# A change to a kernel

A Trainium2 kernel in Tile. Each change is traced through the code before it is run; then its result is given, and at the end why.

## The inputs

From the reference program:

~~~python
D_MODEL = 1024
BATCH = 1
SEQ = 512
DEPTH = 2
GRID_W = 64
CTX_LEN = 256
N_MIXERS = 2
N_HEADS = 16
HEAD_DIM = D_MODEL // N_HEADS
NA_KH = 8
NA_KW = 16
NA_QCB = NA_KW
NA_KCB = 2 * NA_KW
WA_KV_HEADS = 4
WA_GROUPS = N_HEADS // WA_KV_HEADS
WA_WINDOW = 128
WA_BLOCK = 128
D_FF = 2816
FFN_RES = 0.5
ROPE_BASE = 10000.0
N_MOD = 9
ALPHA = (2 * DEPTH) ** 0.25
BETA = (8 * DEPTH) ** -0.25
LN_EPS = 1e-5
NEG_INF = -1e30
N_NA_LAYERS = (DEPTH + 1) // 2
N_WA_LAYERS = DEPTH // 2
kernel_name = "hybrid_natten_swa_macaron_deepnorm"
_drawn_inputs = setup_inputs
def setup_inputs(seed: int = 0) -> dict:
    key = jax.random.key(seed)
    ks = jax.random.split(key, 16)
    f32 = jnp.float32
    dq = N_HEADS * HEAD_DIM
    dkv = WA_KV_HEADS * HEAD_DIM
    def nrm(k, shape, s):
        return jax.random.normal(k, shape, f32) * s
    return {
        "x": nrm(ks[0], (BATCH, SEQ, D_MODEL), 1.0),
        "c": nrm(ks[1], (BATCH, D_MODEL), 1.0),
        "ctx": nrm(ks[2], (BATCH, CTX_LEN, D_MODEL), 1.0),
        "c_ctx": nrm(ks[3], (D_MODEL,), 1.0),
        "w_mod": nrm(ks[4], (DEPTH, D_MODEL, N_MOD * D_MODEL), 0.5 * D_MODEL ** -0.5),
        "b_mod": nrm(ks[5], (DEPTH, N_MOD * D_MODEL), 0.02),
        "ln_g": 1.0 + nrm(ks[6], (DEPTH, 3, D_MODEL), 0.02),
        "ln_b": nrm(ks[7], (DEPTH, 3, D_MODEL), 0.02),
        "ffn_w_in": nrm(ks[8], (DEPTH, 2, D_MODEL, 2 * D_FF), D_MODEL ** -0.5),
        "ffn_w_out": nrm(ks[9], (DEPTH, 2, D_FF, D_MODEL), BETA * D_FF ** -0.5),
        "na_w_qkv": nrm(ks[10], (N_NA_LAYERS, D_MODEL, 3 * dq), D_MODEL ** -0.5),
        "na_w_o": nrm(ks[11], (N_NA_LAYERS, dq, D_MODEL), BETA * dq ** -0.5),
        "na_rpb": nrm(ks[12], (N_NA_LAYERS, N_HEADS, 2 * NA_KH - 1, 2 * NA_KW - 1), 0.1),
        "wa_w_qkv": nrm(ks[13], (N_WA_LAYERS, D_MODEL, dq + 2 * dkv), D_MODEL ** -0.5),
        "wa_w_o": nrm(ks[14], (N_WA_LAYERS, dq, D_MODEL), BETA * dq ** -0.5),
        "wa_sinks": nrm(ks[15], (N_WA_LAYERS, N_HEADS), 0.5),
    }
def setup_inputs(seed=0):
    import zlib
    import numpy as np
    out = dict(_drawn_inputs(seed))
    spreads = {}
    factors = {'ctx': 165.672, 'b_mod': 8.0, 'na_rpb': 58.878, 'wa_sinks': 178.929, 'c_ctx': 3.771}
    for name, (base, spread) in spreads.items():
        noise = np.random.default_rng([zlib.crc32(name.encode()), seed]).standard_normal(out[name].shape)
        drawn = base * np.exp(spread * noise) if base else spread * noise
        out[name] = __import__('jax').numpy.asarray(drawn.astype(out[name].dtype))
    for name, factor in factors.items():
        out[name] = (out[name] * factor).astype(out[name].dtype)
    return out
~~~

## The kernel

This version passes the check below. Parts that the changes do not touch are left out, as marked.

~~~python
import math
from contextlib import ExitStack
import concourse.bass as bass
import concourse.tile as tile
from concourse import mybir
from concourse._compat import with_exitstack
F32 = mybir.dt.float32
F32R = mybir.dt.float32r
BF16 = mybir.dt.bfloat16
I32 = mybir.dt.int32
AF = mybir.ActivationFunctionType
ALU = mybir.AluOpType
AX = mybir.AxisListType
PSUM = bass.MemoryType.PSUM
DRAM = bass.MemoryType.DRAM
P = 128
D = 1024
DT = D // P
NL = 512
NC = 256
NT = NL + NC
FF = 2816
NF = FF // P
NCH = NF // 2
EPS = 1e-5
ALPHA = 4.0 ** 0.25
BIG = 1e30
NH = 16
SLABS = 12
RW = 63
@with_exitstack
def hybrid_kernel(ctx: ExitStack, tc: tile.TileContext, h0, cc, crow, wmod, wmodt, bmod, lnp, wst,
                  rpbp, nmask, sinks, ropec, rmat, ident, wmask, out):
    nc = tc.nc
    cp = ctx.enter_context(tc.tile_pool(name="cp", bufs=1))
    rp = ctx.enter_context(tc.tile_pool(name="rp", bufs=1))
    wp = ctx.enter_context(tc.tile_pool(name="wp", bufs=1))
    tp = ctx.enter_context(tc.tile_pool(name="tp", bufs=1))
    pp = ctx.enter_context(tc.tile_pool(name="pp", bufs=1, space=PSUM))
    dp = ctx.enter_context(tc.tile_pool(name="dp", bufs=1, space=DRAM))
    banks = {"mm": 2, "s": 2, "c": 2, "t": 1, "o": 1}
    def bank(tag, nm):
        return pp.tile([P, 512], F32, tag=tag, name=nm, bufs=banks[tag])
    def t2(nm, tag="t2"):
        return tp.tile([P, 512], F32, tag=tag, name=nm, bufs={"t2": 6, "ln": 2, "sl": 2}[tag])
    c_sb = cp.tile([P, DT, 32], F32, name="c_sb")
    nc.sync.dma_start(c_sb[:], cc[:])
    idn = cp.tile([P, P], F32, name="idn")
    nc.scalar.dma_start(idn[:], ident[:])
    sel = cp.tile([P, 2], F32, name="sel")
    nc.vector.tensor_reduce(out=sel[:], in_=idn[:].rearrange("p (j s) -> p s j", j=4)[:, 0:2, :], axis=AX.X, op=ALU.add)
    bmod_sb = cp.tile([P, 2, 72], F32, name="bmod_sb")
    nc.scalar.dma_start(bmod_sb[:], bmod[:])
    lnp_sb = cp.tile([P, 2, 6, DT], F32, name="lnp_sb")
    nmask_sb = cp.tile([P, 3, 32], F32, name="nmask_sb")
    nsink = cp.tile([P, NH], F32, name="nsink")
    rm_sb = cp.tile([P, P], F32, name="rm_sb")
    onesd = cp.tile([P, P], F32, name="onesd")
    nc.vector.memset(onesd[:], 1.0 / D)
    zero = cp.tile([P, 4], F32, name="zero")
    nc.vector.memset(zero[:], 0.0)
    mod = [cp.tile([P, 72, 2], F32, name=f"mod{i}") for i in range(2)]
    nc.scalar.activation(c_sb[:], c_sb[:], AF.Silu)
    z = [rp.tile([P, NT], F32, name=f"z{d}") for d in range(DT)]
    zl = [t[:, 0:NL] for t in z]
    zspare = rp.tile([P, NL], F32, name="zspare")
    uh = [rp.tile([P, NT], F32R, name=f"uh{d}") for d in range(DT)]
    ul = [rp.tile([P, NT], F32R, name=f"ul{d}") for d in range(DT)]
    def zt(d, c0, c1):
        return zl[d][:, c0:c1] if c1 <= NL else z[d][:, c0:c1]
    wpos, loaded = [0], [None]
    def wunit(slabs=False, again=None):
        i = wpos[0] if again is None else again
        if again is None:
            wpos[0] += 1
        hs, ls = [], []
        for q in range(4):
            nm = f"{i}_{q}" + ("" if again is None else "b")
            raw = wp.tile([P, 512], F32, tag="wr", name=f"wr{nm}", bufs=3)
            loaded[0] = nc.sync.dma_start(raw[:], wst[i, :, q * 512:(q + 1) * 512])
            if slabs:
                hi, lo = [sp.tile([P, 512], F32R, tag="slab", name=f"w{x}{nm}", bufs=SLABS) for x in "hl"]
            else:
                hi, lo = [wp.tile([P, 512], F32R, tag=f"w{x}", name=f"w{x}{nm}", bufs=9) for x in "hl"]
            nc.scalar.copy(hi[:], raw[:])
            nc.gpsimd.tensor_tensor(out=lo[:], in0=raw[:], in1=hi[:].bitcast(F32), op=ALU.subtract)
            hs.append(hi)
            ls.append(lo)
        return hs, ls
    def kw(w, k, c0, c1):
        return [t[k // 2][:, k % 2 * 256 + c0:k % 2 * 256 + c1] for t in w]
    def rw(w, i, c0, c1):
        return [t[c0 // 256][:, i * 256 + c0 % 256:i * 256 + c0 % 256 + c1 - c0] for t in w]
    def mm3(ps, a, b, first, last):
        nc.tensor.matmul(ps, a[0], b[0], start=first, stop=False)
        nc.tensor.matmul(ps, a[0], b[1], start=False, stop=False)
        nc.tensor.matmul(ps, a[1], b[0], start=False, stop=last)
    def mmk(ps, w, m0, c0, c1):
        for k in range(DT):
            mm3(ps, kw(w, k, m0, m0 + P), [t[k][:, c0:c1] for t in (uh, ul)], k == 0, k == DT - 1)
    def gemv(layer, ch, pieces, tag):
        nm = f"{layer}_{ch}"
        ps = bank(tag, f"gm{nm}")
        kt = 0
        for t in pieces:
            for j in range(t.shape[1]):
                q = kt % 4
                nc.tensor.matmul(ps[32 * q:32 * q + 32, :], c_sb[:, kt, :], t[:, j, :], start=kt < 4, stop=kt >= 4,
                                 tile_position=(0, 32 * q))
                kt += 1
        ev = t2(f"gev{nm}")
        nc.scalar.copy(ev[:], ps[:])
        pt = bank(tag, f"gt{nm}")
        for j in range(4):
            nc.tensor.matmul(pt[:, 2 * j:2 * j + 2], ev[:, j * P:(j + 1) * P], sel[:], start=True, stop=True)
        for a in range(2):
            t = ch * 2 + 8 * a if ch < 4 else ch * 4 + 2 * a
            nc.vector.tensor_tensor(out=mod[layer][:, t:t + 2, :], in0=pt[:, 4 * a:4 * a + 4].rearrange("p (t s) -> p t s", s=2),
                                    in1=bmod_sb[:, layer, t:t + 2, None].broadcast_to([P, 2, 2]), op=ALU.add)
    def gemv_bg(layer, ch):
        pieces = []
        for q in range(8):
            t = sp.tile([P, 1, 512], F32, tag="slab", name=f"wm{layer}_{ch}_{q}", bufs=SLABS)
            nc.sync.dma_start(t[:], wmod[ch, q // 4, :, q % 4:q % 4 + 1, :])
            pieces.append(t)
        gemv(layer, ch, pieces, "o")
    bg, last, last_exp = [], [None], [None]
    def gemv_dve(layer, t0, t1):
        cb = []
        def start():
            for i in range(4):
                t = sp.tile([P, 512], F32, tag="slab", name=f"cb{layer}_{t0}_{i}", bufs=SLABS)
                nc.sync.dma_start(t[:], crow[i // 2, i % 2:i % 2 + 1, :].broadcast_to([P, 512]))
                behind(nc.scalar.activation(t[:], t[:], AF.Silu), last_exp[0])
                cb.append(t)
        def products(acc, t, half):
            w = sp.tile([P, 512], F32, tag="slab", name=f"wt{layer}_{t}_{half}", bufs=SLABS)
            nc.sync.dma_start(w[:], wmodt[layer, t, half])
            for st in range(2):
                for q in range(2):
                    junk = t2(f"jk{layer}_{t}_{half}_{st}_{q}", "ln")
                    x = nc.vector.tensor_tensor_reduce(out=junk[:, 0:256], in0=w[:, q * 256:q * 256 + 256],
                                                   in1=cb[2 * st + half][:, q * 256:q * 256 + 256], scale=1.0, scalar=0.0,
                                                   op0=ALU.mult, op1=ALU.add,
                                                   accum_out=acc[:, st, 2 * half + q:2 * half + q + 1])
                    behind(x, last[0])
                    yield
        def steps():
            start()
            for t in range(t0, t1):
                acc = tp.tile([P, 2, 4], F32, tag="gacc", name=f"ga{layer}_{t}", bufs=4)
                for half in range(2):
                    yield from products(acc, t, half)
                nc.vector.tensor_tensor(out=acc[:, :, 0:2], in0=acc[:, :, 0:2], in1=acc[:, :, 2:4], op=ALU.add)
                nc.vector.tensor_tensor(out=acc[:, :, 0:1], in0=acc[:, :, 0:1], in1=acc[:, :, 1:2], op=ALU.add)
                nc.vector.tensor_scalar(out=mod[layer][:, t, :], in0=acc[:, :, 0], scalar1=bmod_sb[:, layer, t:t + 1],
                                        scalar2=None, op0=ALU.add)
        bg.append((8 * (t1 - t0), steps()))
    def tick(n=1):
        for _ in range(n):
            if not bg:
                return
            if next(bg[0][1], "end") == "end":
                bg.pop(0)
    def mvec(layer, m):
        return mod[layer][:, m * 8:m * 8 + 8, :]
    def derive(layer, ln, mlayer, m, q=None):
        nm = f"{layer}_{ln}_{mlayer}_{m}_{q}"
        sl = slice(0, DT) if q is None else slice(q * 2, q * 2 + 2)
        n = sl.stop - sl.start
        sc = cp.tile([P, n, 2], F32, name=f"sc{nm}")
# ... lines 172 to 174 left out
        bi = cp.tile([P, n, 2], F32, name=f"bi{nm}")
# ... lines 176 to 180 left out
        ag = cp.tile([P, DT], F32, name=f"ag{nm}")
        ab = cp.tile([P, DT], F32, name=f"ab{nm}")
# ... lines 183 to 185 left out
    def gate(layer, m, w):
        gt = cp.tile([P, DT, 2], F32, name=f"gt{layer}_{m}")
        nc.vector.tensor_scalar(out=gt[:], in0=mvec(layer, m), scalar1=w, scalar2=None, op0=ALU.mult)
        return gt
    def rows(t):
        return t.rearrange("p (c r) -> p r c", r=8)
    def rowm(t):
        return t.rearrange("p (r c) -> p r c", c=64)
    def mod_out(nm, d, c0, c1, st, prm, rm=False, dd=None):
        sc, bi, ag, ab = prm
        dd = d if dd is None else dd
        n = c1 - c0
        zs = zt(d, c0, c1)
        s1, s2 = sc[:, dd, st:st + 1], bi[:, dd, st:st + 1]
        if nm == "in":
            uf = t2(f"uf{nm}_{d}", "ln" if d < 3 else "t2")
        elif nm == "l0_1":
            uf = gp.tile([P, 256], F32, tag="gs", name=f"uf{nm}_{d}", bufs=6)
        elif n <= 256:
            uf = sp.tile([P, 256], F32, tag="v", name=f"uf{nm}_{d}", bufs=9)
        else:
            uf = sp.tile([P, 512], F32, tag="slab", name=f"uf{nm}_{d}", bufs=SLABS)
        uo, uv, lo, zv = uh[d][:, c0:c1], uf[:, :n], ul[d][:, c0:c1], zs
        if rm:
            uo, uv, lo, zv = rowm(uo), rows(uv), rowm(lo), rows(zs)
        nc.scalar.activation(uf[:, :n], zs, AF.Identity, scale=s1, bias=s2)
        if d in (1, 2, 4, 5, 7):
            hi = nc.scalar.activation(uo, zv, AF.Identity, scale=s1, bias=s2)
        else:
            hi = nc.vector.tensor_scalar(out=uo, in0=zv, scalar1=s1, scalar2=s2, op0=ALU.mult, op1=ALU.add)
        return hi, nc.vector.tensor_tensor(out=lo, in0=uv, in1=uo.bitcast(F32), op=ALU.subtract)
    def keep(d, c0, c1, prm, rm=False):
        zs = zt(d, c0, c1)
        if rm:
            room = zspare[:] if d == 0 else z[d - 1][:, 0:NL]
            nc.gpsimd.tensor_scalar(out=rowm(room), in0=rows(zs), scalar1=prm[2][:, d:d + 1], scalar2=prm[3][:, d:d + 1],
                                    op0=ALU.mult, op1=ALU.add)
            zl[d] = room
        elif prm[2] is None:
            nc.gpsimd.tensor_scalar(out=zs, in0=zs, scalar1=ALPHA, scalar2=0.0, op0=ALU.mult, op1=ALU.add)
        else:
            nc.gpsimd.tensor_scalar(out=zs, in0=zs, scalar1=prm[2][:, d:d + 1], scalar2=prm[3][:, d:d + 1],
                                    op0=ALU.mult, op1=ALU.add)
    def behind(x, y):
        if y is not None and x.ins.engine == y.ins.engine:
            tc.add_manual_dep(x.ins, y.ins.name, mybir.DependencyInfo(
                mybir.DependencyClass.NoSync, mybir.DependencyReason.DATA), reason="order")
    def add(eng, out, a, b):
        eng.tensor_tensor(out=out, in0=a, in1=b, op=ALU.add)
    def rstd(nm, ve, n):
        y, t = [tp.tile([P, 4], F32, tag=x, name=f"{x}{nm}", bufs=2)[:, :n] for x in "yt"]
        nc.vector.tensor_scalar(out=y.bitcast(I32), in0=ve.bitcast(I32), scalar1=-0.5, scalar2=float(0x5F3759DF),
                                op0=ALU.mult, op1=ALU.add)
        for _ in range(3):
            nc.vector.scalar_tensor_tensor(out=t, in0=y, scalar=-0.5, in1=y, op0=ALU.mult, op1=ALU.mult)
            nc.vector.tensor_tensor(out=t, in0=t, in1=ve, op=ALU.mult)
            nc.vector.scalar_tensor_tensor(out=y, in0=t, scalar=1.5, in1=y, op0=ALU.add, op1=ALU.mult)
        return y
    def center(d, c0, c1, pm):
        zs = zt(d, c0, c1)
        nc.vector.tensor_tensor(out=zs, in0=zs, in1=pm, op=ALU.subtract)
        return zs
    def total(nm, n, src, split):
        accs = [t2(f"{nm}_{i}")[:, :n] for i in range(2)]
        for eng, acc, d0, d1 in ((nc.gpsimd, accs[0], 0, split), (nc.vector, accs[1], split, DT)):
            a = src(d0, acc)
            for d in range(d0 + 1, d1):
                if d == DT - 1:
                    add(eng, acc, a, accs[0])
                add(eng, acc, a, src(d, None))
                a = acc
        return accs[1]
    def mean(nm, c0, c1, tag):
        acc = total(f"as{nm}", c1 - c0, lambda d, acc: zt(d, c0, c1), 4)
        pm = bank(tag, f"pm{nm}")[:, :c1 - c0]
        nc.tensor.matmul(pm, onesd[:], acc, start=True, stop=True)
        return pm
    def spread(nm, y, n, tag):
        pr = bank(tag, f"pr{nm}")
        for j in range(n // P):
            x = nc.tensor.matmul(pr[:, j * P:(j + 1) * P], y[:, j:j + 1].broadcast_to([P, P]), idn[:], start=True, stop=True)
        return pr[:, :n], x
    def layer_norm_pe(nm, c0, c1, tags):
# ... lines 269 to 273 left out
        pv = bank(tags[1], f"pv{nm}")
# ... lines 275 to 282 left out
        ve = tp.tile([P, 4], F32, tag="ve", name=f"ve{nm}", bufs=2)[:, :nj]
        nc.vector.tensor_scalar(out=ve, in0=pv[:, :nj], scalar1=EPS, scalar2=None, op0=ALU.add)
        pr, _ = spread(nm, rstd(nm, ve, nj), n, tags[2])
        def norm(d):
            return nc.vector.tensor_tensor(out=zt(d, c0, c1), in0=zt(d, c0, c1), in1=pr, op=ALU.mult)
        return norm
    prev_ln, kept = [None], []
    def layer_norm(nm, c0, c1, tag):
        n = c1 - c0
        nj = n // P
        pm = mean(nm, c0, c1, tag)
        def square(d, acc):
            zs = center(d, c0, c1, pm)
            sq = acc if acc is not None else t2(f"sq{nm}_{d}", "ln")[:, :n]
            nc.scalar.activation(sq, zs, AF.Square)
            return sq
        acc = total(f"aq{nm}", n, square, 3)
        pv = bank(tag, f"pv{nm}")
# ... lines 301 to 303 left out
        ve = tp.tile([P, 4], F32, tag="ve", name=f"ve{nm}", bufs=2)[:, :nj]
        nc.vector.tensor_scalar(out=ve, in0=pv[:, :nj], scalar1=EPS, scalar2=None, op0=ALU.add)
        pr, prev_ln[0] = spread(nm, rstd(nm, ve, nj), n, tag)
        def norm(d):
            return nc.vector.tensor_tensor(out=zt(d, c0, c1), in0=zt(d, c0, c1), in1=pr, op=ALU.mult)
        return norm
    def ln_mod(nm, c0, c1, st, prm, rm, tag):
        norm = layer_norm(nm, c0, c1, tag)
        done = []
        for d in range(DT):
            x = norm(d)
            if d >= 2:
                behind(x, done[d - 2][0])
            if d >= 3:
                behind(x, done[d - 3][1])
            done.append(mod_out(nm, d, c0, c1, st, prm, rm))
        kept.append(lambda: [keep(d, c0, c1, prm, rm) for d in range(DT)])
    def flush():
        while kept:
            kept.pop(0)()
    def accumulate(pd, d, c0, c1, st, gt):
        last[0] = nc.vector.scalar_tensor_tensor(out=zt(d, c0, c1), in0=pd, scalar=gt[:, d, st:st + 1], in1=zt(d, c0, c1),
                                       op0=ALU.mult, op1=ALU.add)
    def ffn(nm, groups, gt, mid, post, units=(), opened={}, head=None, apart=None):
        units = list(units)
        head = head or groups
        def unit(slabs=False):
            return units.pop(0) if units else wunit(slabs)
        def av(w, f, g, gh, gl, ps=None):
            c0, c1, st = g
            n = c1 - c0
            if ps:
                pa, pv = ps
            else:
                pa = bank("mm", f"pa{nm}_{f}_{c0}")
                mmk(pa[:, :n], w, 0, c0, c1)
                pv = bank("c", f"pv{nm}_{f}_{c0}")
                mmk(pv[:, :n], w, P, c0, c1)
            sl = t2(f"sl{nm}_{f}_{c0}", "sl")
            nc.scalar.activation(sl[:, :n], pa[:, :n], AF.Silu)
            nc.vector.tensor_tensor(out=sl[:, :n], in0=pv[:, :n], in1=sl[:, :n], op=ALU.mult)
            nc.scalar.copy(gh[:, c0:c1], sl[:, :n])
            nc.vector.tensor_tensor(out=gl[:, c0:c1], in0=sl[:, :n], in1=gh[:, c0:c1].bitcast(F32), op=ALU.subtract)
        def down(w, ci, gs, g, ticks):
            c0, c1, st = g
            for d in range(DT):
                pd = bank("sst"[d % 3], f"pd{nm}_{ci}_{c0}_{d}")[:, :c1 - c0]
                for i in range(2):
                    mm3(pd, rw(w, i, d * P, (d + 1) * P), [t[:, c0:c1] for t in gs[i]], i == 0, i == 1)
                accumulate(pd, d, c0, c1, st, gts[0])
                if ticks:
                    tick(rate)
        gts = []
        if mid is not None:
            mid()
        gts.append(gt())
        rate = -(-sum(n for n, _ in bg) // (20 * (NCH - 3)))
        for ci in list(range(NCH)) + [("r", NCH - 2)]:
            r = isinstance(ci, tuple)
            i0 = wpos[0]
            late = ci == NCH - 2
            if late:
                again = i0
            w = [wunit(again=again + i) if r else unit(ci == NCH - 1 and i == 2) for i in range(3)]
            cn = f"r{ci[1]}" if r else f"{ci}"
            gs = [[gp.tile([P, NT], F32R, tag="gs", name=f"g{x}{nm}_{cn}_{i}", bufs=6) for x in "hl"] for i in range(2)]
            def avs(*todo):
                for g, i in todo:
                    if ci and ci != NCH - 1 and not r:
                        tick(rate)
                    av(w[i], f"{cn}_{i}", g, *gs[i], opened.get((i, g)) if ci == 0 else None)
            def dn(g):
                down(w[2], cn, gs, g, not r and 0 < ci < NCH - 1)
            if mid is not None and ci == 1:
                bias_tables()
            a, b = groups
            if r:
                avs((b, 0), (b, 1))
                dn(b)
                post(1)
            elif late:
                avs((a, 0), (a, 1))
                dn(a)
            elif ci == NCH - 1:
                avs((a, 0), (a, 1))
                dn(a)
# ... lines 390 to 392 left out
            elif ci == 0 and apart:
                apart()
                avs((head[0], 0), (head[0], 1))
                dn(head[0])
                w[0:2] = [wunit(again=i0 + i) for i in range(2)]
                avs(*[(g, i) for g in head[1:] for i in range(2)])
                for g in head[1:]:
                    dn(g)
            else:
                avs(*([(g, i) for g in head for i in range(2)] if ci == 0 else [(a, 0), (b, 0), (a, 1), (b, 1)]))
                dn(a)
                dn(b)
    def wo_pairs(nm, w, os, groups, gt, tags, base=0):
        for c0, c1, st in groups:
            for d in range(DT):
                pd = bank(tags[d % len(tags)], f"po{nm}_{c0}_{d}")[:, :c1 - c0]
                for i in range(2):
                    mm3(pd, rw(w, i, d * P, (d + 1) * P), [t[:, c0 - base:c1 - base] for t in os[i]], i == 0, i == 1)
                accumulate(pd, d, c0, c1, st, gt)
    evq, trq = [0], [0]
    def evac(out, in_):
        evq[0] += 1
        if evq[0] % 2:
            nc.scalar.copy(out, in_)
        else:
            nc.vector.tensor_copy(out, in_)
    def slab(nm):
        return sp.tile([P, NT], F32R, tag="slab", name=nm, bufs=SLABS)
    LOW, HIGH = slice(0, 64), slice(64, 128)
    def stack_q(q0, q1, c0, c1, src, scale):
        for q, hi, lo in ((q0, LOW, HIGH), (q1, HIGH, LOW)):
            nc.scalar.activation(q[hi, c0:c1], src[hi, :], AF.Copy, scale=scale)
            nc.vector.scalar_tensor_tensor(out=q[lo, c0:c1], in0=src[hi, :], scalar=scale, in1=q[hi, c0:c1].bitcast(F32),
                                           op0=ALU.mult, op1=ALU.subtract)
    def stack_k(k0, k1, kl0, kl1, c0, c1, src):
        for k, kl, own, other in ((k0, kl0, LOW, HIGH), (k1, kl1, HIGH, LOW)):
            nc.scalar.copy(k[own, c0:c1], src[own, :])
            nc.scalar.copy(k[other, c0:c1], src[own, :])
            nc.vector.tensor_tensor(out=kl[own, c0:c1], in0=src[own, :], in1=k[own, c0:c1].bitcast(F32), op=ALU.subtract)
            nc.scalar.copy(kl[other, c0:c1], kl[own, c0:c1].bitcast(F32))
    def scores(ps, q, k, kl, qc, kc):
        nc.tensor.matmul(ps, q[:, qc], k[:, kc], start=True, stop=False)
        nc.tensor.matmul(ps, q[:, qc], kl[:, kc], start=False, stop=True)
    def v_tiles(nm, w, js=range(NT // P), tags=("mm",)):
        res = []
        for j in js:
            ps = bank(tags[j % len(tags)], f"v{nm}_{j}")
            for k in range(DT):
                mm3(ps[:, :256], [t[k][:, j * P:(j + 1) * P] for t in (uh, ul)], kw(w, k, 0, 256), k == 0, k == DT - 1)
            vt = vtile(f"vt{nm}_{j}")
            evac(vt[:], ps[:, :256])
            res.append(vt)
        return res
    def vtile(nm):
        return sp.tile([P, 256], F32, tag="v", name=nm, bufs=9)
    def transpose(nm, p, order, tags):
        trq[0] += 1
        pt = bank(tags[trq[0] % len(tags)], f"tp{nm}")
        for j, s in enumerate(order):
            nc.tensor.transpose(pt[:, j * P:(j + 1) * P], p[:, s * P:(s + 1) * P], idn[:])
        n = len(order) * P
        evac(p[:, :n], pt[:, :n])
        return p
    def pv_mm(po, terms):
        for i, t in enumerate(terms):
            for h in range(2):
                nc.tensor.matmul(po[64 * h:64 * h + 64, :], t[h][0], t[h][1], start=i == 0, stop=i == len(terms) - 1)
    def split_o(oh, ol, po):
        nc.scalar.copy(oh, po)
        nc.vector.tensor_tensor(out=ol, in0=po, in1=oh.bitcast(F32), op=ALU.subtract)
    def scale_p(p, r):
        nc.gpsimd.tensor_scalar(out=p, in0=p, scalar1=r, scalar2=0.0, op0=ALU.mult, op1=ALU.add)
    def small(tag, nm):
        return tp.tile([P, 2], F32, tag=tag, name=nm, bufs=4)
    xd = dp.tile([NH, 8, RW, 8], F32, name="xd")
    yd = dp.tile([NH, 8, 16, RW * 8], F32, name="yd")
    def constants():
        for t, src in ((lnp_sb, lnp), (nmask_sb, nmask), (rm_sb, rmat)):
            behind(nc.sync.dma_start(t[:], src[:]), loaded[0])
        nc.sync.dma_start(nsink[:], sinks[:].broadcast_to([P, NH]))
        nc.vector.tensor_scalar(out=nsink[:], in0=nsink[:], scalar1=-1.0, scalar2=None, op0=ALU.mult)
    def bias_tables():
        for r in range(8):
            behind(nc.sync.dma_start(xd[:, r], rpbp[:, :, 7 - r:15 - r]), loaded[0])
        for h in range(NH):
            nc.sync.dma_start(yd[h], xd[h].rearrange("r c e -> r (c e)")[:, None, :].broadcast_to([8, 16, RW * 8]))
    KS = [0, 64, 192, 256]
    def na_mixer(gt, ctx_ln, post):
        def proj(qd):
            i0 = wpos[0]
            ws = [None, None]
            qk = [[slab(f"n{x}{qd}_{pr}") for x in ("q0", "q1", "k0", "k1", "l0", "l1")] for pr in range(2)]
            def half(pr, c0, c1, again=None):
                if ws[pr] is None or again is not None:
                    ws[pr] = wunit(again=again)
                sl = qk[pr]
                tag = "c" if qd == 0 and pr else "mm"
                ps = bank(tag, f"pq{qd}_{pr}_{c0}")[:, :c1 - c0]
                mmk(ps, ws[pr], 0, c0, c1)
                stack_q(*sl[0:2], c0, c1, ps, -0.125)
                ps = bank(tag, f"pk{qd}_{pr}_{c0}")[:, :c1 - c0]
                mmk(ps, ws[pr], P, c0, c1)
                stack_k(*sl[2:6], c0, c1, ps)
# ... lines 496 to 500 left out
                vt = v_tiles(f"n{qd}", wv, range(4), ("mm", "c"))
                half(0, NL, NT, i0)
                half(1, NL, NT, i0 + 1)
                vt += v_tiles(f"n{qd}", wv, range(4, 6), ("mm", "c"))
# ... lines 505 to 516 left out
        def vcols(t, pr, h):
            return t[:, pr * 128 + h * 64:pr * 128 + h * 64 + 64]
        def lat(qd, pr, st, oh, ol, cbs=range(4)):
# ... lines 520 to 522 left out
            for h in range(2):
                hh = qd * 4 + pr * 2 + h
                nb = gp.tile([P, 3, 256], F32, tag="gs", name=f"nb{hh}_{cbs[0]}", bufs=6)
# ... lines 526 to 583 left out
        def o_tiles(qd):
            return [[gp.tile([P, NT], F32R, tag="gs", name=f"o{x}{qd}_{pr}", bufs=6) for x in "hl"] for pr in range(2)]
        st = proj(0)
# ... lines 587 to 597 left out
        def wo2(i):
            wo_pairs(f"n2_{i}", w2, os, g3[i:i + 1], gt, ("c", "mm"))
        def wo3(i):
            wo_pairs(f"n3_{i}", w3, room[i], g3[i:i + 1], gt, ("c", "mm"), g3[i][0])
        def lat3(i, pr):
            lat(3, pr, st, *room[i][pr], range(2 * i, 2 * i + 2))
        def c3(pr):
            cself(3, pr, st, *room[2][pr])
# ... lines 606 to 618 left out
    mkb = cp.tile([P, 2, P], BF16, name="mkb")
    idb = cp.tile([P, P], BF16, name="idb")
    nc.vector.tensor_copy(idb[:], idn[:])
    def wa_mixer(gt, ctx_ln, post):
        rc = []
        for i in range(2):
            t = gp.tile([P, NL], F32, tag="gs", name=f"rc{i}", bufs=6)
# ... lines 626 to 629 left out
        nc.vector.tensor_copy(mkb[:].rearrange("p a b -> p (a b)"), mk[:, 0:256])
        def rope(nm, ps, scale):
            qe = t2(f"qe{nm}")
            nc.scalar.activation(qe[:], ps[:], AF.Copy, scale=scale)
            pr = bank("mm", f"pr{nm}")
            nc.tensor.matmul(pr[:], rm_sb[:], qe[:], start=True, stop=True)
            sn = t2(f"sn{nm}")
            nc.vector.tensor_tensor(out=sn[:], in0=pr[:], in1=rc[1][:], op=ALU.mult)
            nc.gpsimd.tensor_tensor(out=qe[:], in0=qe[:], in1=rc[0][:], op=ALU.mult)
            nc.vector.tensor_tensor(out=sn[:], in0=qe[:], in1=sn[:], op=ALU.add)
            return sn
# ... lines 641 to 649 left out
        def proj(u):
            w = wunit()
            qs = []
            for i in range(2):
                ps = bank("mm", f"wq{u}_{i}")
                mmk(ps[:], w, i * P, 0, NL)
                sl = [slab(f"wq{u}_{i}_{x}") for x in range(2)]
                stack_q(*sl, 0, NL, rope(f"q{u}_{i}", ps, -0.125), 1.0)
                qs.append(sl)
            return qs
# ... lines 660 to 670 left out
            def sink(h):
                return nsink[:, hd + 4 * h:hd + 4 * h + 1]
# ... lines 673 to 730 left out
                def vcols(t, h):
                    return t[:, (kp * 2 + h) * 64:(kp * 2 + h + 1) * 64]
# ... lines 733 to 737 left out
        def o_tiles(u):
            return [[gp.tile([P, NT], F32R, tag="gs", name=f"wo{x}{u}_{i}", bufs=6) for x in "hl"] for i in range(2)]
# ... lines 740 to 755 left out
    g3 = g1 + g2[1:]
    first, opened = [], []
    def open_av():
        for f in range(2):
            opened.append([(bank("mm", f"pa0a_{f}"), bank("c", f"pv0a_{f}"))] +
                          [(bank("s", "pa0a_b"), bank("s", "pv0a_b"))] * (f == 0))
    def step_av(q, f):
        for (c0, c1, _), ps in zip(g2, opened[f]):
            for i in range(2):
                for k in (2 * q, 2 * q + 1):
                    mm3(ps[i][:, :c1 - c0], kw(first[f], k, i * P, i * P + P), [t[k][:, c0:c1] for t in (uh, ul)],
                        k == 0, k == DT - 1)
    with tc.tile_pool(name="pre", bufs=1) as fp:
        open_av()
        for q in range(4):
            pieces = []
            for i in range(2):
                t = fp.tile([P, 4, 512], F32, tag="wm", name=f"wm0_{q}_{i}", bufs=7)
                nc.sync.dma_start(t[:], wmod[q, i])
                pieces.append(t)
            for d in (2 * q, 2 * q + 1):
                nc.sync.dma_start(z[d][:], h0[:, d, :])
            gemv(0, q, pieces, "ot"[q % 2])
            if q < 2:
# ... lines 780 to 791 left out
        step_av(3, 0)
        step_av(3, 1)
    gp = ctx.enter_context(tc.tile_pool(name="gp", bufs=1))
    sp = ctx.enter_context(tc.tile_pool(name="sp", bufs=1))
    cur = {}
    def lnpost(key, groups, layer, ln, mlayer, m, rm=False, tag="ooo"):
        def post(gi):
            if key not in cur:
                cur[key] = derive(layer, ln, mlayer, m)
            c0, c1, st = groups[gi]
            ln_mod(f"{key}_{gi}", c0, c1, st, cur[key], rm and c1 <= NL, tag[gi])
            if gi == len(groups) - 1:
                flush()
        return post
    def final(gi):
        c0, c1, st = g1[gi]
# ... lines 808 to 817 left out
    def late_gate():
        for ch in (4, 5):
            gemv_bg(0, ch)
        constants()
# ... lines 822 to 830 left out
    gemv_dve(1, 40, 72)
    post3 = lnpost("l3", g2, 1, 0, 1, 3, True)
    ffn("1a", g2, lambda: gate(1, 2, 0.5), None, lambda gi: post3(gi) if gi == 0 else None)
    post4 = lnpost("l4", g1, 1, 1, 1, 6, tag="to")
    wa_mixer(gate(1, 5, 1.0), lambda: post3(1), post4)
    ffn("1b", g1, lambda: gate(1, 8, 0.5), None, final,
        apart=lambda: post4(1))
def _tokens(a):
    return a.T.reshape(DT, P, -1).transpose(1, 0, 2)
def _k_unit(w):
    return w.reshape(DT, P, 256).transpose(1, 0, 2).reshape(P, 2048)
def _r_unit(w):
    return w.reshape(2, P, 4, 256).transpose(1, 2, 0, 3).reshape(P, 2048)
def _layout(np, x, c, ctx, c_ctx, w_mod, b_mod, ln_g, ln_b, ffn_w_in, ffn_w_out,
            na_w_qkv, na_w_o, na_rpb, wa_w_qkv, wa_w_o, wa_sinks):
    f = np.float32
    a = {}
    xg = x[0].reshape(8, 64, D).transpose(1, 0, 2).reshape(NL, D)
    a["h0"] = _tokens(np.concatenate([xg, ctx[0]], 0))
    cc = np.zeros((P, DT, 32), f)
    cc[:, :, 0] = c[0].reshape(DT, P).T
    cc[:, :, 1] = c_ctx.reshape(DT, P).T
    a["cc"] = cc
    a["crow"] = np.stack([c[0], c_ctx]).reshape(2, 2, 512)
    w = w_mod[0].reshape(2, 4, P, 9 * D)
    cols = [np.r_[q * 256:q * 256 + 256, D + q * 256:D + q * 256 + 256] for q in range(4)]
    a["wmod"] = np.stack([w[..., c] for c in cols + [np.r_[2 * D:2 * D + 512], np.r_[2 * D + 512:3 * D]]]).transpose(0, 1, 3, 2, 4)
    a["wmodt"] = w_mod.transpose(0, 2, 1).reshape(2, 72, P, 2, 512).transpose(0, 1, 3, 2, 4)
    a["bmod"] = b_mod.reshape(2, 72, P).transpose(2, 0, 1)
    a["lnp"] = np.stack([ln_g.reshape(6, DT, P), ln_b.reshape(6, DT, P)]).transpose(3, 0, 1, 2)
    units = []
    def ffn_units(i, j):
        for ci in range(NCH):
            for q in (2 * ci, 2 * ci + 1):
                units.append(_k_unit(np.concatenate([ffn_w_in[i, j][:, q * P:(q + 1) * P],
                                                     ffn_w_in[i, j][:, FF + q * P:FF + (q + 1) * P]], 1)))
            units.append(_r_unit(ffn_w_out[i, j][2 * ci * P:2 * (ci + 1) * P]))
    ffn_units(0, 0)
    wq = na_w_qkv[0]
    for qd in range(4):
        for pr in range(2):
            o = (qd * 2 + pr) * P
            units.append(_k_unit(np.concatenate([wq[:, o:o + P], wq[:, D + o:D + o + P]], 1)))
        units.append(_k_unit(wq[:, 2 * D + qd * 256:2 * D + (qd + 1) * 256]))
        if qd:
            units.append(_r_unit(na_w_o[0][(qd - 1) * 256:qd * 256]))
    units.append(_r_unit(na_w_o[0][768:1024]))
    ffn_units(0, 1)
# ... lines 879 to 897 left out
    for v, cb in enumerate((0, 1, 3)):
# ... lines 899 to 924 left out
_NAMES = ["h0", "cc", "crow", "wmod", "wmodt", "bmod", "lnp", "wst", "rpbp", "nmask", "sinks", "ropec", "rmat", "ident", "wmask"]
def kernel(**inputs):
# ... lines 927 to 934 left out
    for name in _NAMES:
        a = _np.ascontiguousarray(lay[name])
        arrays[f"in_{name}_dram"] = a
        args.append(nc.dram_tensor(f"in_{name}_dram", a.shape, _mybir.dt.from_np(a.dtype), kind="ExternalInput").ap())
    args.append(nc.dram_tensor("out_0_dram", (P, DT, NL), F32, kind="ExternalOutput").ap())
# ... lines 940 to 944 left out
~~~

## The check

Each version is built for the chip and then run in the instruction-level simulator with its race detector on. The run must end, and the outputs must be finite and agree with the reference within bounds. A version can fail by a data race, a semaphore race, a deadlock, NaN or inf, wrong values, a read of memory that it has not written, or a refusal by the build. The simulator fills memory that was never written with NaN and refuses most reads of bytes that still belong to an earlier tile. Tile gives a tile its slot at its first write; tiles of one tag take their slots in the order in which the code first writes them, while other ready work may be reordered; a deadlock over slots is found when the kernel is built.

## Change 1, to the kernel above

~~~diff
--- before.py
+++ after.py
@@ -27,6 +27,8 @@
 BIG = 1e30
 NH = 16
 SLABS = 12
+RING = 8
+RAWS = 5
 RW = 63
 @with_exitstack
 def hybrid_kernel(ctx: ExitStack, tc: tile.TileContext, h0, cc, crow, wmod, wmodt, bmod, lnp, wst,
@@ -69,6 +71,22 @@
     def zt(d, c0, c1):
         return zl[d][:, c0:c1] if c1 <= NL else z[d][:, c0:c1]
     wpos, loaded = [0], [None]
+    def raw_quarter(i, q, nm):
+        raw = wp.tile([P, 512], F32, tag="wr", name=f"wr{nm}", bufs=RAWS)
+        loaded[0] = nc.sync.dma_start(raw[:], wst[i, :, q * 512:(q + 1) * 512])
+        return raw
+    def ring_pair(nm):
+        return [wp.tile([P, 512], F32R, tag=f"w{x}", name=f"w{x}{nm}", bufs=RING) for x in "hl"]
+    def split_w(hi, lo, src):
+        nc.scalar.copy(hi[:], src[:])
+        nc.gpsimd.tensor_tensor(out=lo[:], in0=src[:], in1=hi[:].bitcast(F32), op=ALU.subtract)
+    ph, phase_of = {}, [None, ExitStack()]
+    def phase(x):
+        if phase_of[0] != x:
+            phase_of[1].close()
+            ph.clear()
+            phase_of[0] = x
+            ph[x] = phase_of[1].enter_context(tc.tile_pool(name=f"ph{x}", bufs=1, reuse_waits="tile"))
     def wunit(slabs=False, again=None):
         i = wpos[0] if again is None else again
         if again is None:
@@ -76,19 +94,19 @@
         hs, ls = [], []
         for q in range(4):
             nm = f"{i}_{q}" + ("" if again is None else "b")
-            raw = wp.tile([P, 512], F32, tag="wr", name=f"wr{nm}", bufs=3)
-            loaded[0] = nc.sync.dma_start(raw[:], wst[i, :, q * 512:(q + 1) * 512])
+            raw = raw_quarter(i, q, nm)
             if slabs:
-                hi, lo = [sp.tile([P, 512], F32R, tag="slab", name=f"w{x}{nm}", bufs=SLABS) for x in "hl"]
+                hi, lo = [ph["S"].tile([P, 512], F32R, tag="slab", name=f"w{x}{nm}", bufs=SLABS) for x in "hl"]
             else:
-                hi, lo = [wp.tile([P, 512], F32R, tag=f"w{x}", name=f"w{x}{nm}", bufs=9) for x in "hl"]
-            nc.scalar.copy(hi[:], raw[:])
-            nc.gpsimd.tensor_tensor(out=lo[:], in0=raw[:], in1=hi[:].bitcast(F32), op=ALU.subtract)
+                hi, lo = ring_pair(nm)
+            split_w(hi, lo, raw)
             hs.append(hi)
             ls.append(lo)
         return hs, ls
     def kw(w, k, c0, c1):
         return [t[k // 2][:, k % 2 * 256 + c0:k % 2 * 256 + c1] for t in w]
+    def bw(w, k, m):
+        return [t[m * 2 + k // 4][:, k % 4 * P:k % 4 * P + P] for t in w]
     def rw(w, i, c0, c1):
         return [t[c0 // 256][:, i * 256 + c0 % 256:i * 256 + c0 % 256 + c1 - c0] for t in w]
     def mm3(ps, a, b, first, last):
@@ -98,6 +116,9 @@
     def mmk(ps, w, m0, c0, c1):
         for k in range(DT):
             mm3(ps, kw(w, k, m0, m0 + P), [t[k][:, c0:c1] for t in (uh, ul)], k == 0, k == DT - 1)
+    def mmb(ps, w, m, c0, c1):
+        for k in range(DT):
+            mm3(ps, bw(w, k, m), [t[k][:, c0:c1] for t in (uh, ul)], k == 0, k == DT - 1)
     def gemv(layer, ch, pieces, tag):
         nm = f"{layer}_{ch}"
         ps = bank(tag, f"gm{nm}")
@@ -120,42 +141,36 @@
     def gemv_bg(layer, ch):
         pieces = []
         for q in range(8):
-            t = sp.tile([P, 1, 512], F32, tag="slab", name=f"wm{layer}_{ch}_{q}", bufs=SLABS)
+            t = t2(f"wm{layer}_{ch}_{q}").rearrange("p (a b) -> p a b", a=1)
             nc.sync.dma_start(t[:], wmod[ch, q // 4, :, q % 4:q % 4 + 1, :])
             pieces.append(t)
         gemv(layer, ch, pieces, "o")
     bg, last, last_exp = [], [None], [None]
     def gemv_dve(layer, t0, t1):
-        cb = []
-        def start():
-            for i in range(4):
-                t = sp.tile([P, 512], F32, tag="slab", name=f"cb{layer}_{t0}_{i}", bufs=SLABS)
-                nc.sync.dma_start(t[:], crow[i // 2, i % 2:i % 2 + 1, :].broadcast_to([P, 512]))
-                behind(nc.scalar.activation(t[:], t[:], AF.Silu), last_exp[0])
-                cb.append(t)
-        def products(acc, t, half):
-            w = sp.tile([P, 512], F32, tag="slab", name=f"wt{layer}_{t}_{half}", bufs=SLABS)
+        acc = tp.tile([P, 48, 2, 2], F32, tag="gacc", name=f"ga{layer}_{t0}", bufs=1)[:, 0:t1 - t0]
+        def products(t, half, cb):
+            w = ph["T"].tile([P, 512], F32, tag="wt", name=f"wt{layer}_{t}_{half}", bufs=2)
             nc.sync.dma_start(w[:], wmodt[layer, t, half])
             for st in range(2):
-                for q in range(2):
-                    junk = t2(f"jk{layer}_{t}_{half}_{st}_{q}", "ln")
-                    x = nc.vector.tensor_tensor_reduce(out=junk[:, 0:256], in0=w[:, q * 256:q * 256 + 256],
-                                                   in1=cb[2 * st + half][:, q * 256:q * 256 + 256], scale=1.0, scalar=0.0,
-                                                   op0=ALU.mult, op1=ALU.add,
-                                                   accum_out=acc[:, st, 2 * half + q:2 * half + q + 1])
-                    behind(x, last[0])
-                    yield
+                junk = t2(f"jk{layer}_{t}_{half}_{st}", "ln")
+                x = nc.vector.tensor_tensor_reduce(out=junk[:], in0=w[:], in1=cb[st][:], scale=1.0, scalar=0.0,
+                                                   op0=ALU.mult, op1=ALU.add, accum_out=acc[:, t - t0, half, st:st + 1])
+                behind(x, last[0])
+                yield
         def steps():
-            start()
-            for t in range(t0, t1):
-                acc = tp.tile([P, 2, 4], F32, tag="gacc", name=f"ga{layer}_{t}", bufs=4)
-                for half in range(2):
-                    yield from products(acc, t, half)
-                nc.vector.tensor_tensor(out=acc[:, :, 0:2], in0=acc[:, :, 0:2], in1=acc[:, :, 2:4], op=ALU.add)
-                nc.vector.tensor_tensor(out=acc[:, :, 0:1], in0=acc[:, :, 0:1], in1=acc[:, :, 1:2], op=ALU.add)
-                nc.vector.tensor_scalar(out=mod[layer][:, t, :], in0=acc[:, :, 0], scalar1=bmod_sb[:, layer, t:t + 1],
-                                        scalar2=None, op0=ALU.add)
-        bg.append((8 * (t1 - t0), steps()))
+            for half in range(2):
+                cb = []
+                for st in range(2):
+                    t = ph["T"].tile([P, 512], F32, tag="cb", name=f"cb{layer}_{t0}_{half}_{st}", bufs=2)
+                    nc.sync.dma_start(t[:], crow[st, half:half + 1, :].broadcast_to([P, 512]))
+                    behind(nc.scalar.activation(t[:], t[:], AF.Silu), last_exp[0])
+                    cb.append(t)
+                for t in range(t0, t1):
+                    yield from products(t, half, cb)
+            nc.vector.tensor_tensor(out=acc[:, :, 0, :], in0=acc[:, :, 0, :], in1=acc[:, :, 1, :], op=ALU.add)
+            nc.vector.tensor_tensor(out=mod[layer][:, t0:t1, :], in0=acc[:, :, 0, :],
+                                    in1=bmod_sb[:, layer, t0:t1, None].broadcast_to([P, t1 - t0, 2]), op=ALU.add)
+        bg.append((4 * (t1 - t0), steps()))
     def tick(n=1):
         for _ in range(n):
             if not bg:
@@ -202,9 +217,9 @@
         elif nm == "l0_1":
             uf = gp.tile([P, 256], F32, tag="gs", name=f"uf{nm}_{d}", bufs=6)
         elif n <= 256:
-            uf = sp.tile([P, 256], F32, tag="v", name=f"uf{nm}_{d}", bufs=9)
+            uf = ph["S"].tile([P, 256], F32, tag="v", name=f"uf{nm}_{d}", bufs=9)
         else:
-            uf = sp.tile([P, 512], F32, tag="slab", name=f"uf{nm}_{d}", bufs=SLABS)
+            uf = ph["S"].tile([P, 512], F32, tag="slab", name=f"uf{nm}_{d}", bufs=SLABS)
         uo, uv, lo, zv = uh[d][:, c0:c1], uf[:, :n], ul[d][:, c0:c1], zs
         if rm:
             uo, uv, lo, zv = rowm(uo), rows(uv), rowm(lo), rows(zs)
@@ -336,9 +351,9 @@
                 pa, pv = ps
             else:
                 pa = bank("mm", f"pa{nm}_{f}_{c0}")
-                mmk(pa[:, :n], w, 0, c0, c1)
+                mmb(pa[:, :n], w, 0, c0, c1)
                 pv = bank("c", f"pv{nm}_{f}_{c0}")
-                mmk(pv[:, :n], w, P, c0, c1)
+                mmb(pv[:, :n], w, 1, c0, c1)
             sl = t2(f"sl{nm}_{f}_{c0}", "sl")
             nc.scalar.activation(sl[:, :n], pa[:, :n], AF.Silu)
             nc.vector.tensor_tensor(out=sl[:, :n], in0=pv[:, :n], in1=sl[:, :n], op=ALU.mult)
@@ -354,12 +369,114 @@
                 if ticks:
                     tick(rate)
         gts = []
+        nb = groups[-1][1] // 256
+        n2 = nb * P
+        def half(t, h):
+            return t[:, 0:nb * 256].rearrange("p (a s b) -> p s a b", s=2, b=P)[:, h]
+        def as_half(t):
+            return t.rearrange("p (a b) -> p a b", b=P)
+        ts = [[[None, None] for _ in range(4)] for _ in range(3)]
+        def sums():
+            saved = dp.tile([2, 4, P, n2], F32, name=f"sv{nm}")
+            for j in range(4):
+                for x, t in enumerate((uh, ul)):
+                    nc.sync.dma_start(saved[x, j].rearrange("p (a b) -> p a b", b=P), half(t[j], 1).bitcast(F32))
+                x1, x2, x3, x4 = [t2(f"x{nm}_{j}_{i}")[:, 0:n2] for i in range(4)]
+                def op(eng, out, a, b, o):
+                    a, b = [half(y[0], y[1]).bitcast(F32) if isinstance(y, tuple) else as_half(y) for y in (a, b)]
+                    eng.tensor_tensor(out=as_half(out), in0=a, in1=b, op=o)
+                k = j + 4
+                op(nc.vector, x1, (uh[j], 1), (uh[j], 0), ALU.subtract)
+                op(nc.vector, x1, x1, (ul[j], 1), ALU.add)
+                op(nc.vector, x1, x1, (ul[j], 0), ALU.subtract)
+                op(nc.gpsimd, x3, (uh[k], 1), (uh[j], 1), ALU.subtract)
+                op(nc.gpsimd, x3, x3, (ul[k], 1), ALU.add)
+                op(nc.gpsimd, x3, x3, (ul[j], 1), ALU.subtract)
+                op(nc.vector, x2, (uh[k], 1), x1, ALU.subtract)
+                op(nc.vector, x2, x2, (ul[k], 1), ALU.add)
+                op(nc.vector, x4, x2, (uh[k], 0), ALU.subtract)
+                op(nc.vector, x4, x4, (ul[k], 0), ALU.subtract)
+                for i, x in enumerate((x1, x2, x3)):
+                    hi, lo = [ph["T"].tile([P, 384], F32R, tag=f"T{i}{j}{y}", name=f"T{nm}_{i}_{j}{y}", bufs=1)[:, 0:n2] for y in "hl"]
+                    nc.scalar.copy(hi, x)
+                    nc.vector.tensor_tensor(out=lo, in0=x, in1=hi.bitcast(F32), op=ALU.subtract)
+                    ts[i][j] = [as_half(hi), as_half(lo)]
+                nc.scalar.copy(half(uh[j], 1), as_half(x4))
+                nc.vector.tensor_tensor(out=half(ul[j], 1), in0=as_half(x4), in1=half(uh[j], 1).bitcast(F32), op=ALU.subtract)
+            return saved
+        def restore(saved):
+            for j in range(4):
+                for x, t in enumerate((uh, ul)):
+                    nc.gpsimd.dma_start(half(t[j], 1), saved[x, j].rearrange("p (a b) -> p a b", b=P))
+        def quarters():
+            u = wpos[0]
+            wpos[0] += 1
+            a11, a12, a21, a22 = [raw_quarter(u, q, f"{u}_{q}") for q in range(4)]
+            def tt(eng, n, a, b, o):
+                t = t2(f"S{u}_{n}")
+                eng.tensor_tensor(out=t[:], in0=a[:], in1=b[:], op=o)
+                return t
+            def pair(n, src):
+                hi, lo = ring_pair(f"{u}_{n}")
+                split_w(hi, lo, src)
+                return hi, lo
+            out = [pair("a11", a11), pair("a12", a12)]
+            s1 = tt(nc.vector, 1, a21, a22, ALU.add)
+            s2 = tt(nc.vector, 2, s1, a11, ALU.subtract)
+            out += [pair("s2", s2), pair("s1", s1)]
+            s4 = tt(nc.gpsimd, 4, a12, s2, ALU.subtract)
+            s3 = tt(nc.gpsimd, 3, a11, a21, ALU.subtract)
+            return out + [pair("s4", s4), pair("s3", s3), pair("a22", a22)]
+        def seven(un, gh, gl):
+            w = quarters()
+            plain = [[[half(t[h4 * 4 + k], h) for t in (uh, ul)] for k in range(4)] for h4, h in ((0, 0), (1, 0), (1, 1), (0, 1))]
+            b11, b21, b22, x4 = plain
+            def product(n, tag, b):
+                ps = bank(tag, f"p{n}{un}")
+                for k in range(4):
+                    mm3(as_half(ps[:, 0:n2]), [t[:, k * P:(k + 1) * P] for t in w[n]], b[k], k == 0, k == 3)
+                return ps[:, 0:n2]
+            def op(out, x, y, o=ALU.add, eng=nc.vector):
+                eng.tensor_tensor(out=out, in0=x, in1=y, op=o)
+            sa, sb = [t2(f"y{un}_{i}", "sl")[:, 0:n2] for i in range(2)]
+            y = gp.tile([P, NT], F32, tag="gs", name=f"y{un}", bufs=6)
+            va, vb = y[:, 0:n2], y[:, n2:2 * n2]
+            nc.scalar.copy(va, product(0, "mm", b11))
+            op(sa, product(1, "o", b21), va)
+            nc.scalar.activation(sa, sa, AF.Silu)
+            op(va, product(2, "mm", ts[1]), va)
+            nc.scalar.copy(vb, product(3, "c", ts[0]))
+            op(sb, va, vb, eng=nc.gpsimd)
+            op(sb, product(4, "c", b22), sb)
+            nc.scalar.activation(sb, sb, AF.Silu)
+            op(va, product(5, "mm", ts[2]), va)
+            op(vb, va, vb)
+            op(va, va, product(6, "o", x4), ALU.subtract)
+            for h, (v, x) in enumerate(((va, sa), (vb, sb))):
+                op(v, v, x, ALU.mult)
+                nc.scalar.copy(half(gh, h), as_half(v))
+                op(half(gl, h), as_half(v), half(gh, h).bitcast(F32), ALU.subtract)
         if mid is not None:
             mid()
         gts.append(gt())
         rate = -(-sum(n for n, _ in bg) // (20 * (NCH - 3)))
         for ci in list(range(NCH)) + [("r", NCH - 2)]:
             r = isinstance(ci, tuple)
+            if not r and 0 < ci < NCH - 2:
+                gs = [[gp.tile([P, NT], F32R, tag="gs", name=f"g{x}{nm}_{ci}_{i}", bufs=6) for x in "hl"] for i in range(2)]
+                for i in range(2):
+                    seven(f"{nm}_{ci}_{i}", *gs[i])
+                    tick(2 * rate)
+                if ci == NCH - 3:
+                    restore(saved)
+                w = [None, None, wunit()]
+                for g in ([(0, NL, 0)] if nb == 2 else groups):
+                    down(w[2], f"{ci}", gs, g, True)
+                if mid is not None and ci == 1:
+                    bias_tables()
+                continue
+            if ci == NCH - 2:
+                phase("S")
             i0 = wpos[0]
             late = ci == NCH - 2
             if late:
@@ -369,13 +486,9 @@
             gs = [[gp.tile([P, NT], F32R, tag="gs", name=f"g{x}{nm}_{cn}_{i}", bufs=6) for x in "hl"] for i in range(2)]
             def avs(*todo):
                 for g, i in todo:
-                    if ci and ci != NCH - 1 and not r:
-                        tick(rate)
                     av(w[i], f"{cn}_{i}", g, *gs[i], opened.get((i, g)) if ci == 0 else None)
             def dn(g):
-                down(w[2], cn, gs, g, not r and 0 < ci < NCH - 1)
-            if mid is not None and ci == 1:
-                bias_tables()
+                down(w[2], cn, gs, g, ci == NCH - 2)
             a, b = groups
             if r:
                 avs((b, 0), (b, 1))
@@ -394,7 +507,7 @@
                 apart()
                 avs((head[0], 0), (head[0], 1))
                 dn(head[0])
-                w[0:2] = [wunit(again=i0 + i) for i in range(2)]
+                w = [wunit(again=i0 + i) for i in range(3)]
                 avs(*[(g, i) for g in head[1:] for i in range(2)])
                 for g in head[1:]:
                     dn(g)
@@ -402,6 +515,9 @@
                 avs(*([(g, i) for g in head for i in range(2)] if ci == 0 else [(a, 0), (b, 0), (a, 1), (b, 1)]))
                 dn(a)
                 dn(b)
+            if ci == 0:
+                phase("T")
+                saved = sums()
     def wo_pairs(nm, w, os, groups, gt, tags, base=0):
         for c0, c1, st in groups:
             for d in range(DT):
@@ -417,7 +533,7 @@
         else:
             nc.vector.tensor_copy(out, in_)
     def slab(nm):
-        return sp.tile([P, NT], F32R, tag="slab", name=nm, bufs=SLABS)
+        return ph["S"].tile([P, NT], F32R, tag="slab", name=nm, bufs=SLABS)
     LOW, HIGH = slice(0, 64), slice(64, 128)
     def stack_q(q0, q1, c0, c1, src, scale):
         for q, hi, lo in ((q0, LOW, HIGH), (q1, HIGH, LOW)):
@@ -444,7 +560,7 @@
             res.append(vt)
         return res
     def vtile(nm):
-        return sp.tile([P, 256], F32, tag="v", name=nm, bufs=9)
+        return ph["S"].tile([P, 256], F32, tag="v", name=nm, bufs=9)
     def transpose(nm, p, order, tags):
         trq[0] += 1
         pt = bank(tags[trq[0] % len(tags)], f"tp{nm}")
@@ -763,7 +879,7 @@
         for (c0, c1, _), ps in zip(g2, opened[f]):
             for i in range(2):
                 for k in (2 * q, 2 * q + 1):
-                    mm3(ps[i][:, :c1 - c0], kw(first[f], k, i * P, i * P + P), [t[k][:, c0:c1] for t in (uh, ul)],
+                    mm3(ps[i][:, :c1 - c0], bw(first[f], k, i), [t[k][:, c0:c1] for t in (uh, ul)],
                         k == 0, k == DT - 1)
     with tc.tile_pool(name="pre", bufs=1) as fp:
         open_av()
@@ -792,7 +908,7 @@
         step_av(3, 0)
         step_av(3, 1)
     gp = ctx.enter_context(tc.tile_pool(name="gp", bufs=1))
-    sp = ctx.enter_context(tc.tile_pool(name="sp", bufs=1))
+    ctx.callback(lambda: phase_of[1].close())
     cur = {}
     def lnpost(key, groups, layer, ln, mlayer, m, rm=False, tag="ooo"):
         def post(gi):
@@ -839,6 +955,11 @@
     return a.T.reshape(DT, P, -1).transpose(1, 0, 2)
 def _k_unit(w):
     return w.reshape(DT, P, 256).transpose(1, 0, 2).reshape(P, 2048)
+def _stack1(ws):
+    import numpy
+    return numpy.stack(ws, 1)
+def _b_unit(a, v):
+    return _stack1([w.reshape(2, 4, P, P).transpose(2, 0, 1, 3) for w in (a, v)]).reshape(P, 2048)
 def _r_unit(w):
     return w.reshape(2, P, 4, 256).transpose(1, 2, 0, 3).reshape(P, 2048)
 def _layout(np, x, c, ctx, c_ctx, w_mod, b_mod, ln_g, ln_b, ffn_w_in, ffn_w_out,
@@ -862,8 +983,7 @@
     def ffn_units(i, j):
         for ci in range(NCH):
             for q in (2 * ci, 2 * ci + 1):
-                units.append(_k_unit(np.concatenate([ffn_w_in[i, j][:, q * P:(q + 1) * P],
-                                                     ffn_w_in[i, j][:, FF + q * P:FF + (q + 1) * P]], 1)))
+                units.append(_b_unit(ffn_w_in[i, j][:, q * P:(q + 1) * P], ffn_w_in[i, j][:, FF + q * P:FF + (q + 1) * P]))
             units.append(_r_unit(ffn_w_out[i, j][2 * ci * P:2 * (ci + 1) * P]))
     ffn_units(0, 0)
     wq = na_w_qkv[0]
~~~

### Trace

1. Hunks in order.
- Constants `RING = 8`, `RAWS = 5`.
- New helpers `raw_quarter`, `ring_pair`, `split_w`, `phase`. Tag `wr` goes 3→5 and tags `wh`/`wl` go 9→8.
- `wunit` uses the helpers, with slab units in `ph["S"]`. `bw`/`mmb` read the new column layout.
- `gemv_bg` moves from `slab` (12) to `t2` (6). `gemv_dve` moves to `ph["T"]` tags `wt`, `cb` and one `gacc` tile.
- `mod_out`, `slab` and `vtile` move from `sp` to `ph["S"]`.
- `ffn` gains `sums`, `restore`, `quarters`, `seven` (seven products for chunks 1..8), phase switches and a three-unit reload under `apart`.
- `step_av` uses `bw`. `sp` is dropped and a close callback added. The host gets `_b_unit`.

2. Layout. `w.reshape(2, 4, P, P).transpose(2, 0, 1, 3)` gives (p, k-half, k, col), and `_stack1` puts the matrix index m after p. Quarter q of 512 columns is therefore m = q // 2, k-half = q % 2. `bw` reads `t[m * 2 + k // 4]` at `k % 4 * P`: for k=5, m=1 that is quarter 3, block 1, as laid out. The quarters are a11, a12 (gate rows) and a21, a22 (value rows). The mixers still build units with `_k_unit` and read them with `kw`.

3. Algebra. In `sums`, x1 = B12−B11, x3 = B22−B12, x2 = B22−x1, x4 = x2−B21, each with hi and lo parts included. In `quarters`, s1 = a21+a22, s2 = s1−a11, s4 = a12−s2, s3 = a11−a21. `seven` runs as follows:
- va = a11·B11, then sa = a12·B21 + va, which is C11.
- va += s2·x2; vb = s1·x1.
- sb = va + vb + s4·B22, which is C12.
- va += s3·x3; vb = va + vb, which is C22; va −= a22·x4, which is C21.

The returned order a11, a12, s2, s1, s4, s3, a22 matches products 0..6, and `ts[1]`, `ts[0]`, `ts[2]` are x2, x1, x3. The final pairs (va, sa) for half 0 and (vb, sb) for half 1 are value times Silu(gate). This is exact in algebra.

4. Token halves. `half` takes alternate 128 blocks. With nb=3 the pairs are blocks (0,1), (2,3), (4,5), so latent and large context columns are not subtracted from each other when the latent span is 0..511. n2 = 384 or 256 and fits one bank. Every column of `gh`, `gl` up to 768 (or 512) is written before `down` reads it.

5. Is B12 lost? x4 overwrites `half(uh[j], 1)` and `half(ul[j], 1)`. The writes stand after the `saved` DMAs and after every read by x1 and x3 of that j; Tile tracks those reads against the overwrite. `restore` at ci=8 follows both `seven` calls, and the next reader is `av` at ci=9. Source F32 and destination F32R make a cast, which the Trainium skill gives to the GpSimd queue only, and `nc.gpsimd.dma_start` is that queue. The saving DMA bitcasts its source to F32, so it is a plain copy on sync. The values are already rounded F32R bits, so the round trip keeps them.

6. Ring slots. In `wunit` chunks three units make 12 `wh` tiles over 8 slots. Unit 2 needs unit 0's slots, which free after `av` with i=0, and no `av` reads unit 2, so the order progresses. In `seven`, 7 pairs are written in the order the products use them. At ci=10 units 0 and 1 fill all 8 slots and unit 2 sits in 8 of 12 slabs. Under `apart`, unit 2 can no longer stay resident, and the diff reloads it: `w = [wunit(again=i0 + i) for i in range(3)]`.

7. Raw slots. `quarters` holds a11..a22 together, 4 ≤ 5; at 3 this would have stuck. Closed.

8. `gemv_bg`: 8 pieces in a 6-slot tag before any matmul is written. Does this stick? Piece 7 needs piece 1 released, and piece 1's only reader is the matmul with kt=0, which needs its own DMA and bank `o`. It does not depend on piece 7, so it can issue while the DMA waits. `ev` follows in order. The 12-over-9 `wunit` pattern had the same shape. No cycle.

9. `gs` (6): first writes per chunk are y0, gh0, gl0, y1, gh1, gl1. Both y tiles die within their `seven`; the others die after `down`. The next chunk's y0 and gh0 reuse the y slots and gl0 waits for `down`, which needs nothing later. `sl` (2) holds sa and sb, dead at the multiply. `t2` in `sums` has four per j, all dead once split.

10. Phases: is `ph["T"]` asked for after it closes? `tick` also runs at ci=9, inside S, where `ph` has no "T". Ticks in T per chunk with two groups: 2·2·rate + 16·rate = 20·rate, over 8 chunks 160·rate, and `rate` is total / 160 rounded up. A generator yields 4·(t1−t0) times, so all products lie within T. For `gemv_dve(1, 40, 72)`: 128 yields, rate 1, ending at tick 129. Were a total exactly 160, the 161st step at ci=9 does only the sums on `acc` and `mod`, with no T tile. The other calls sit in the left-out lines 822 to 830; an `acc` width of 48 gives 192, rate 2, also done in T. With nb=2 only 96·rate run, but `1b` comes after the last printed call and 129 < 160 has drained `bg`.

11. `ph["S"]` before it opens: the first S is at ci=9 of the first FFN. Earlier `mod_out` calls named `in` use `t2`. `apart` runs before `phase("T")`, while S from the previous FFN is open. Pool order: the callback is registered after `gp`, so the phase pool closes first. Any use of `sp` in the left-out lines cannot be seen.

12. `gemv_dve` data: `accum_out=acc[:, t - t0, half, st:st + 1]` fills all four sums per t; the final add joins the halves and adds bias over both streams. `cb` (2) is rewritten for half 1 after half 0's last reads. Good.

13. Engine legality. GpSimd operands in `sums`, `quarters` and `op(sb, va, vb, eng=nc.gpsimd)` are all SBUF. Each VectorE op has at most one PSUM input, with the other in SBUF. Products use banks `mm`, `c`, `o`, each read by tracked instructions. `t2(...).rearrange` is called on the tile rather than on a slice, and `reuse_waits="tile"` is a builder option; neither is contradicted by printed code.

14. Space per partition. `wp`: 5·2048 + 16·2048 = 43008, before 3·2048 + 18·2048 = 43008. S: 12·3072 + 9·1024 = 46080, as `sp` was. T: 24·1536 + 4·2048 = 45056, smaller than S. `gacc` goes from 4·32 = 128 to 768 bytes, growth 640. The large pools come to 75776 + 43008 + 20480 + 18432 + 46080 = 203776, and `cp` with the small tags adds about 9 KB under roughly 212992. The exact total needs left-out tiles; growth is small, but the margin is thin.

15. Weighing. No fault follows from the printed lines. The riskiest new access is the overwriting of `uh`/`ul` half 1 by x4, closed by `saved` before it and `restore(saved)` at `ci == NCH - 3`. Remaining risks are thin space, pool reuse between phases, and left-out lines. The forecast is a pass.

Verdict before the run: it passes the check (chance of passing: 75 in 100).

### Result

The version passed the check.

## Why change 1 passed

A near version deadlocked:

~~~text
DeadlockException: Deadlock detected!
Tile wh50_0b_11857 (needed by I-11859, InstTensorCopy from kernel.py::81) is waiting for a slot of tag 'wh' of pool 'wp' (bufs=8); all of that tag's slots are held by wh49_0b_11833, wh49_1b_11839, wh49_2b_11845, wh49_3b_11851, wh51_0_11403, wh51_1_11409, wh51_2_11415, wh51_3_11421.
Tile wr52_1_12358 (needed by I-12359, InstDMACopy from kernel.py::76) is waiting for a slot of tag 'wr' of pool 'wp' (bufs=5); all of that tag's slots are held by wr50_0b_11855, wr50_1b_11861, wr50_2b_11867, wr50_3b_11873, wr52_0_12356.
[cut]
~~~

From that version to this one (the hunks that bear on the fault; one other is left out):

~~~diff
--- before.py
+++ after.py
@@ -521,5 +508,5 @@
                 avs((head[0], 0), (head[0], 1))
                 dn(head[0])
-                w[0:2] = [wunit(again=i0 + i) for i in range(2)]
+                w = [wunit(again=i0 + i) for i in range(3)]
                 avs(*[(g, i) for g in head[1:] for i in range(2)])
                 for g in head[1:]:
~~~

The tightest place is the reload under `apart`, with tags `wh` and `wl` cut from 9 slots to `RING = 8`. Counting units (33 for the first FFN, 16 for the neighbourhood mixer) makes 49, 50 and 51 the three units of chunk 0 in the second FFN.

The near version reloaded only the first two. In its message, unit 51 held four `wh` slots, reloaded unit 49 the other four, and `wh50_0b_11857` waited. Unit 51 would be freed only by the later `dn`. Unit 49b is freed by the last `av` with index 0. The order `[(g, i) for g in head[1:] for i in range(2)]` puts an `av` on unit 50b before that if `head[1:]` holds two groups. That is likely (`g3 = g1 + g2[1:]`), but the call is not printed.

A ninth slot likely protected the starting kernel: one 50b tile could open the next `mm` and `c` banks, so later groups' products could run. Not run.

Here `w = [wunit(again=i0 + i) for i in range(3)]` makes `dn(head[0])` the last reader of the old unit 51. Units 49b and 50b then fit the 8 slots exactly, and 51b takes slots that 49b frees before any `dn` needs it. The rule, slots given at first write in code order, is the check's; the held slots come from the message.

On a chip. No chip run of this version is shown, and a pass in the simulator leaves that open.

The trace in hindsight. Step 6 decided it: it counted 12 tiles over 8 slots and quoted the three-unit reload. Step 6 was incomplete, though: it said unit 2 "can no longer stay resident" without showing the cycle, and did not run the group order for a head of three groups, where the first reloaded unit stays held past the first use of the second. Step 10 relied partly on the left-out `gemv_dve` calls, step 11 on unseen uses of `sp`, and step 14 on a total that could not be formed. The pass settles those three for the build and simulator: the pools fitted, no use of a missing pool stopped the build, and phase reuse held.

To carry over. When a weight ring shrinks to exactly two units, list for every chunk order which units stay live across a reload, and check that the last reader of at least one held unit does not come after the first use of the unit waiting for slots.
